# A change to a kernel

A Trainium2 kernel in raw Bass. Each change is traced through the code before it is run; then its result is given, and at the end why.

## The inputs

From the reference program:

~~~python
D_MODEL = 1024
BATCH = 1
SEQ = 1024
DEPTH = 2
GRID_W = 64
CTX_LEN = 256
MLA_HEADS = 8
MLA_NOPE = 64
MLA_ROPE = 32
MLA_V = 64
MLA_QK = MLA_NOPE + MLA_ROPE
MLA_WIDTH = MLA_HEADS * MLA_V
Q_RANK = 256
KV_RANK = 128
SC_WIDTH = 256
SC_K = 3
CF_WIDTH = 256
CF_K = 31
D_MIX = MLA_WIDTH + SC_WIDTH + CF_WIDTH
IN_SPLITS = (Q_RANK, KV_RANK, MLA_ROPE, MLA_WIDTH, SC_WIDTH, SC_WIDTH, SC_WIDTH, SC_WIDTH, 2 * CF_WIDTH, CF_WIDTH)
D_IN = Q_RANK + KV_RANK + MLA_ROPE + MLA_WIDTH + 4 * SC_WIDTH + 3 * CF_WIDTH
ROPE_THETA = 10000.0
Q_BLOCK = 128
EPS = 1e-6
LN_EPS = 1e-5
DEPTH_2 = 1
N_BRANCH = 3
BRANCH_WIDTH = 512
SSM_HEADS = 8
SSM_HEAD_DIM = 64
SSM_INNER = 512
SSM_GROUPS = 2
SSM_STATE = 128
SSM_CONV = 4
SSD_CHUNK = 128
SSM_XBC = SSM_INNER + 2 * SSM_GROUPS * SSM_STATE
SB_HEADS = 4
SB_HEAD_DIM = 128
SB_INNER = 512
SB_BLOCK = 128
GDN_HEADS = 4
GDN_HEAD_DIM = 128
GDN_INNER = 512
GDN_CONV = 4
GDN_CHUNK = 64
MOE_GROUPS = 4
EXPERTS_PER_GROUP = 8
N_EXPERTS = 32
def setup_inputs(seed=0):
    out = dict(first_inputs(seed))
    for name, value in second_inputs(seed + 1).items():
        if name != "x":
            out[name + "_2"] = value
    return out
def setup_inputs(seed=0):
    import zlib
    import numpy as np
    out = dict(_drawn_inputs(seed))
    spreads = {}
    factors = {'ctx': 4.997,
     'q_norm_w': 8.0,
     'kv_norm_w': 8.0,
     'q_head_norm_w': 8.0,
     'k_head_norm_w': 8.0,
     'cf_conv_b': 7.451,
     'cf_ln_w': 8.0,
     'cf_ln_b': 8.0,
     'cf_pw_b': 7.261,
     'b_ada_2': 3.131,
     'norm_mix_2': 8.0,
     'norm_ffn_2': 6.846,
     'ssm_conv_b_2': 33.77,
     'ssm_d_2': 64.0,
     'ssm_norm_2': 8.0,
     'sb_q_norm_2': 8.0,
     'sb_k_norm_2': 8.0,
     'gdn_a_log_2': 2.676,
     'gdn_norm_2': 8.0,
     'b_group_2': 25.211,
     'b_router_2': 8.0}
    for name, (base, spread) in spreads.items():
        noise = np.random.default_rng([zlib.crc32(name.encode()), seed]).standard_normal(out[name].shape)
        drawn = base * np.exp(spread * noise) if base else spread * noise
        out[name] = jnp.asarray(drawn.astype(out[name].dtype))
    for name, factor in factors.items():
        out[name] = (out[name] * factor).astype(out[name].dtype)
    return out
~~~

## The kernel

This version passes the check below. Parts that the changes do not touch are left out, as marked.

~~~python
from contextlib import ExitStack, contextmanager
import numpy as np
import concourse.bass as bass
from concourse import mybir
ALU = mybir.AluOpType
ACT = mybir.ActivationFunctionType
AX = mybir.AxisListType
F32 = mybir.dt.float32
F32R = mybir.dt.float32r
P = 128
D = 1024
DK = D // P
SEQ = 1024
CTX = 256
# ... lines 15 to 18 left out
HEADS, NOPE, ROPE, VD = 8, 64, 32, 64
QK = NOPE + ROPE
# ... lines 21 to 37 left out
def sbuf(nc, name, shape, dtype):
    return nc.sbuf_tensor(f"{name}_{nc.next_id()}", shape, dtype)
@contextmanager
def sbuf_views(nc, name, shape):
    with sbuf(nc, name, shape, F32) as plain:
        size = 4 * int(np.prod(shape[1:]))
        yield plain, nc.alloc_sbuf_tensor_at(f"{name}_r{nc.next_id()}", shape, F32R, offset=nc.sbuf_base - size)
def psum(nc, name, shape, dtype):
    return nc.psum_tensor(f"{name}_{nc.next_id()}", shape, dtype)
@contextmanager
def stage(nc, names):
# ... lines 49 to 66 left out
def vector_rows(a):
    tiles, rows = [0] * 4, []
# ... lines 69 to 72 left out
    def add_turned(name, tile, ap):
        row = tiles[tile]
        add(name, tile, ap, QK)
        half = ROPE // 2
# ... lines 77 to 107 left out
def load_vectors(nc, k, a):
    rows, tiles = vector_rows(a)
# ... lines 110 to 112 left out
        ps = es.enter_context(psum(nc, "vector_turned", [P, 4, P], F32))
        @block.gpsimd
        def _(pool):
            nc.gpsimd.memset(raw[:, :, :], 0.0).then_inc(s.cleared, 1)
            nc.gpsimd.memset(k.ones[:, :], 1.0).then_inc(s.cleared, 1)
        @block.sync
        def _(sp):
            sp.dma_start(k.mats[:, :, :], a.mats).then_inc(s.mats_in, 16)
            sp.dma_start(k.sel[:, :], a.sel).then_inc(s.sel_in, 16)
            sp.wait_ge(s.cleared, 2)
            for _, tile, row, n, ap, first, width in rows:
                sp.dma_start(raw[row:row + n, tile, first:first + width], ap).then_inc(s.rows_in, 16)
        @block.tensor
        def _(pe):
            pe.wait_ge(s.mats_in, 16)
            pe.wait_ge(s.sel_in, 16)
            pe.wait_ge(s.rows_in, 16 * len(rows))
            for t in range(4):
                last = nc.tensor.transpose(ps[:, t, :], raw[:, t, :], k.ident)
            last.then_inc(s.turned, 1)
        @block.scalar
        def _(act):
            act.wait_ge(s.turned, 1)
            nc.scalar.activation(k.vec[:, :, :], ps[:, :, :], ACT.Copy).then_inc(s.copied, 1)
# ... lines 137 to 141 left out
    for part in parts:
# ... lines 143 to 161 left out
def weight_ring(nc, name):
    with ExitStack() as es:
        s = es.enter_context(stage(nc, "ring_in0 ring_in1 ring_rounded ring_rest"))
        w = es.enter_context(nc.sbuf_tensor(f"{name}_w_{nc.next_id()}", [P, 2, DK, P], F32, side="right"))
        rest = nc.alloc_sbuf_tensor_at(f"{name}_r_{nc.next_id()}", [P, 2, DK, P], F32R, offset=nc.sbuf_top)
        hi = es.enter_context(nc.sbuf_tensor(f"{name}_hi_{nc.next_id()}", [P, 2, DK, P], F32R, side="right"))
# ... lines 168 to 189 left out
        ps = [es.enter_context(psum(nc, f"{name}_ps{t}", [P, 512], F32)) for t in range(per)]
# ... lines 191 to 205 left out
        def _(pool):
            for n in range(split_before, split_here):
                rest_half(nc, ring, pool, n)
# ... lines 209 to 239 left out
def split_gemm(nc, k, name, parts, blocks, extra=None, after=None):
# ... lines 241 to 244 left out
    with ExitStack() as es, stage(nc, names) as s, nc.Block() as block:
        w, rest = es.enter_context(sbuf_views(nc, f"{name}_w", [P, 2, DK, P]))
        hi = es.enter_context(sbuf(nc, f"{name}_hi", [P, 2, DK, P], F32R))
        ps = [es.enter_context(psum(nc, f"{name}_ps{t}", [P, 512], F32)) for t in range(per)]
# ... lines 249 to 252 left out
        def _(sp):
            sp.sem_inc(s.products, 2 * per)
            def load(g, slot, part, p, turn):
                for c in range(2):
                    sp.wait_ge(s.products, g * per + (per + (c + 1) * nb))
                    sp.dma_start(w[:, c, :, :], part[1](p)[:, :, c * P:(c + 1) * P]).then_inc(w_in[c], 16)
                if after:
                    after(sp, s, g)
            walk(sp, load)
        @block.gpsimd
        def _(pool):
            def split(g, slot, part, p, turn):
                for c in range(2):
                    pool.wait_ge(s.rounded, 2 * g + c + 1)
                    nc.gpsimd.tensor_tensor(rest[:, c, :, :], w[:, c, :, :], hi[:, c, :, :].bitcast(F32), ALU.subtract)\
                        .then_inc(s.split, 1)
            walk(pool, split)
# ... lines 270 to 284 left out
        def _(act):
            act.sem_inc(s.evacuated, per)
            def round_columns(g, c):
                act.wait_ge(w_in[c], 16 * g + 16)
                nc.scalar.activation(hi[:, c, :, :], w[:, c, :, :], ACT.Copy).then_inc(s.rounded, 1)
            def evacuate(g, slot, part, p, turn):
                if len(part) > 3:
                    part[3](act, s, g)
                for c in range(2):
                    for b in range(nb):
                        t = c * nb + b
                        act.wait_ge(s.products, g * per + (2 * per + t + 1))
                        part[2](p, c, b, ps[t][:, 0:blocks[b][1]], slot).then_inc(s.evacuated, 1)
# ... lines 298 to 304 left out
def gemm(nc, k, name, parts, rhs, widths, dk=DK, extra=None, slots=2):
# ... lines 306 to 308 left out
    with ExitStack() as es, stage(nc, names) as s, nc.Block() as block:
        w = es.enter_context(sbuf(nc, f"{name}_w", [P, slots, dk, 256], F32))
        ps = [es.enter_context(psum(nc, f"{name}_ps{t}", [P, 512], F32)) for t in range(per)]
# ... lines 312 to 315 left out
        def _(sp):
            sp.sem_inc(s.products, slots * per)
            def load(g, slot, part, p, turn):
                sp.wait_ge(s.products, (g + 1) * per)
                sp.dma_start(w[:, slot, :, :], part[1](p)).then_inc(w_in[slot], 16)
            walk(sp, load)
# ... lines 322 to 335 left out
        def _(act):
            act.sem_inc(s.evacuated, per)
            def evacuate(g, slot, part, p, turn):
                if len(part) > 3:
                    part[3](act, s, g)
                for c in range(2):
                    for b in range(nb):
                        t = c * nb + b
                        act.wait_ge(s.products, g * per + (slots * per + t + 1))
                        part[2](p, c, b, ps[t][:, 0:widths[b]], slot).then_inc(s.evacuated, 1)
# ... lines 346 to 353 left out
        def _(act):
            for i, name in enumerate(names):
                nc.scalar.activation(dst[:, :, i], col(k, name, 0, DK), ACT.Silu).then_inc(s.done, 1)
# ... lines 357 to 369 left out
        def _(dve):
            nc.vector.tensor_scalar(dst[:, :, :], mod[:, scale_at:scale_at + DK, :], 1.0, None, ALU.add)\
                .then_inc(s.plus_one, 1)
            dve.wait_ge(s.plus_one, 1)
            for i in range(2):
                nc.vector.tensor_tensor(dst[:, :, i], dst[:, :, i], col(k, norm, 0, DK), ALU.mult)\
                    .then_inc(s.scaled, 1)
def rms_modulate(nc, k, blocks, factor, mod, shift_at, kept=None, ring=None, columns=None, edges=()):
    src, dst = k.x, k.h
    names = "kept0 kept1 kept2 cleared squared summed logged root_ready scaled shifted rounded rest"
    with ExitStack() as es, stage(nc, names) as s, nc.Block() as block:
# ... lines 381 to 383 left out
        ps = [es.enter_context(psum(nc, f"rm_ps{i}", [P, 512], F32)) for i in range(2)]
        if kept is not None:
            @block.sync
            def _(sp):
                if ring:
                    for n in range(2):
                        load_half(sp, ring, n, columns)
                for i, (t0, w, _) in enumerate(blocks):
                    sp.dma_start(kept[:, :, t0:t0 + w], src[:, :, t0:t0 + w]).then_inc(s.all[i], 16)
                for i in range(len(blocks)):
                    sp.wait_ge(s.all[i], 16)
        @block.scalar
        def _(act):
            nc.scalar.preload_act_table_set(LN_EXP)
            def round_block(act, i):
                t0, w, which = blocks[i]
                act.wait_ge(s.all[i], 16)
                for j in range(DK):
                    act.wait_ge(s.scaled, i * DK + j + 1)
                    nc.scalar.activation(k.x_r[:, j, t0:t0 + w], dst[:, j, t0:t0 + w], ACT.Identity,
                                         bias=mod[:, shift_at + j, which:which + 1]).then_inc(s.rounded, 1)
# ... lines 405 to 427 left out
        def _(pe):
            for i, (t0, w, _) in enumerate(blocks):
                if i >= 2:
                    pe.wait_ge(s.logged, i - 1)
                for j in range(DK):
                    n = i * DK + j
                    pe.wait_ge(s.squared, n + 1)
                    nc.tensor.matmul(ps[i % 2][:, 0:w], k.ones[:, :], sq[n % 4][:, 0:w],
                                     start=j == 0, stop=j == DK - 1).then_inc(s.summed, 1)
        @block.vector
        def _(dve):
            def take_rest(i):
                t0, w, which = blocks[i]
                for j in range(DK):
                    dve.wait_ge(s.rounded, i * DK + j + 1)
                    nc.vector.scalar_tensor_tensor(k.h_r[:, j, t0:t0 + w], dst[:, j, t0:t0 + w],
                                                   mod[:, shift_at + j, which:which + 1],
                                                   k.x_r[:, j, t0:t0 + w].bitcast(F32), ALU.add, ALU.subtract)\
                        .then_inc(s.rest, 1)
# ... lines 447 to 458 left out
            def _(pool):
                for n in range(2):
                    rest_half(nc, ring, pool, n)
                ring.halves = 2
                for edge in edges:
                    nc.gpsimd.memset(edge, 0.0).then_inc(s.cleared, 1)
        if kept is None:
            @block.gpsimd
            def _(pool):
                for i, (t0, w, which) in enumerate(blocks):
                    for j in range(DK):
                        pool.wait_ge(s.scaled, i * DK + j + 1)
                        nc.gpsimd.tensor_scalar(dst[:, j, t0:t0 + w], dst[:, j, t0:t0 + w],
                                                mod[:, shift_at + j, which:which + 1], None, ALU.add)\
                            .then_inc(s.shifted, 1)
def turn_in(nc, k, dst, sources):
    tiles = [(ap[i * P:(i + 1) * P, :], t0 + i * P) for ap, t0 in sources for i in range(ap.shape[0] // P)]
    with ExitStack() as es, stage(nc, "in0 in1 turned copied") as s, nc.Block() as block:
        raw = [es.enter_context(sbuf(nc, f"ti_raw{i}", [P, D], F32)) for i in range(2)]
        ps = [es.enter_context(psum(nc, f"ti_ps{i}", [P, 4, P], F32)) for i in range(4)]
        row_in = (s.in0, s.in1)
        @block.sync
        def _(sp):
            for i, (ap, _) in enumerate(tiles):
                if i >= 2:
                    sp.wait_ge(s.turned, 2 * (i - 1))
                sp.dma_start(raw[i % 2][:, :], ap).then_inc(row_in[i % 2], 16)
        @block.tensor
        def _(pe):
            for i in range(len(tiles)):
                pe.wait_ge(row_in[i % 2], 16 * (i // 2 + 1))
                for h in range(2):
                    n = 2 * i + h
                    if n >= 4:
                        pe.wait_ge(s.copied, n - 3)
                    for q in range(4):
                        c = 4 * h + q
                        last = nc.tensor.transpose(ps[n % 4][:, q, :], raw[i % 2][:, c * P:(c + 1) * P], k.ident)
                    last.then_inc(s.turned, 1)
        @block.scalar
        def _(act):
            for i, (_, t0) in enumerate(tiles):
                for h in range(2):
                    n = 2 * i + h
                    act.wait_ge(s.turned, n + 1)
                    nc.scalar.activation(dst[:, 4 * h:4 * h + 4, t0:t0 + P], ps[n % 4][:, :, :], ACT.Copy)\
# ... lines 505 to 512 stand in the diff
        def _(pe):
            for i in range(n_tiles):
                t0 = t_first + i * P
# ... lines 516 to 522 stand in the diff
        @block.scalar
        def _(act):
            for i in range(n_tiles):
                if i >= 2:
                    act.wait_ge(stored[i % 2], 16 * (i // 2))
# ... lines 528 to 541 stand in the diff
    return ([] if blocks[0][0] == CTX else [(0, 0, CTX)]) + [(CTX, GAP, SEQ)]
def short_branch(nc, k, l, blocks, u, sc):
    def program(block, s, walk, prime):
        @block.vector
        def _(dve):
            step = Chain(dve, s.sc_step)
# ... lines 548 to 567 left out
def conv_branches(nc, k, l, w_in, cf_pw, blocks, u, sc, ring):
# ... lines 569 to 575 left out
    with ExitStack() as es:
# ... lines 577 to 583 left out
        ring_gemm(nc, k, "cf", ring, [(1, lambda p: cols_of(w_in, C_CF, p), to_places(u, PAD, ACT.Copy)),
# ... lines 585 to 618 left out
            def sb(n, shape):
                return es2.enter_context(sbuf(nc, n, shape, F32))
# ... lines 621 to 634 left out
            def _(pool):
                rest_half(nc, ring, pool, pending)
                ring.halves = pending + 1
            @block.sync
            def _(sp):
                sp.dma_start(pw[:, :, :], cf_pw.rearrange("(k p) n -> p k n", p=P)).then_inc(s.pw_in, 16)
# ... lines 641 to 705 left out
        t0, w, _ = blocks[b]
        return nc.scalar.activation(cq[:, c, t0:t0 + w], ps, ACT.Copy)
    def evac_kv(p, c, b, ps, slot):
        t0, w, _ = blocks[b]
# ... lines 710 to 721 left out
    for chunks, _ in items:
# ... lines 723 to 728 left out
        ps = [es.enter_context(psum(nc, f"ng_ps{i}", [P, 512], F32)) for i in range(2)]
# ... lines 730 to 763 left out
        def _(dve):
            for i, (chunks, _) in enumerate(items):
                dve.wait_ge(s.rooted, i + 1)
                for ap, weight in chunks:
                    nc.vector.scalar_tensor_tensor(ap, ap, weight, rt[i % 2][:, 0:ap.shape[1]], ALU.mult, ALU.mult)\
                        .then_inc(s.normed, 1)
def attention(nc, k, a, l, last, cq, ckv, kr, ahead):
    scale = float(QK) ** -0.5
    NT = T1 // P
# ... lines 773 to 806 left out
    whole, hi, rest = {"q": qt, "k": kt}, {"q": q_hi, "k": k_hi}, {"q": q_rest, "k": k_rest}
# ... lines 808 to 812 left out
    with ExitStack() as es, stage(nc, names) as s, nc.Block() as block:
        def sb(n, shape, dt=F32):
            return es.enter_context(sbuf(nc, n, shape, dt))
# ... lines 816 to 826 left out
        mx_r, ident_r = sb("mx_r", [P, NT], F32R), sb("ident_r", [P, P], F32R)
        S = [es.enter_context(psum(nc, f"scores{i}", [P, 512], F32)) for i in range(2)]
# ... lines 829 to 832 left out
        def squares_of(i):
            kind, _, w = made[i]
            return (sqk[i - first_k] if kind == "k" else sqq[i % 2])[0:QK, 0:w]
        @block.sync
        def _(sp):
            w_uq = a.w_uq[l].rearrange("(k p) (h n) -> p k h n", p=P, h=HEADS)
            half = ROPE // 2
# ... lines 840 to 851 left out
        def _(pool):
            once = Chain(pool, s.set_once)
            one = k.ones[QK:QK + 1, 0:1].broadcast_to([1, T1])
            once(nc.gpsimd.memset(mx[:, :, :], -1e30))
            for i in range(2):
                for row, value in ((k_hi, 1.0), (k_rest, 0.0), (q_rest, 0.0)):
                    once(nc.gpsimd.tensor_scalar(row[i][QK:QK + 1, :], one, value, None, ALU.mult))
            for i in range(2):
                once(nc.gpsimd.memset(vp[i][:, :, VD:2 * VD], 1.0))
        @block.tensor
        def _(pe):
            def project(g, i):
                kind, t0, w = made[i]
# ... lines 865 to 872 left out
                else:
                    if g == 0:
                        pe.wait_ge(s.q_in, 96)
                    rows = QK if t0 < CTX else P
# ... lines 877 to 976 left out
        def _(act):
            def square(g, i):
                kind = made[i][0]
                rows = NOPE if kind == "k" else QK
# ... lines 981 to 998 left out
            def round_made(g, i):
                kind, t0, w = made[i]
# ... lines 1001 to 1069 left out
        def _(dve):
            step = Chain(dve, s.rope_step)
            def scale_made(g, i):
                kind, t0, w = made[i]
# ... lines 1074 to 1097 left out
            def take_rest(g, i):
                kind, t0, w = made[i]
# ... lines 1100 to 1184 left out
def project_residual(nc, k, name, w, src, src_r, blocks, mod, gate_at, kept, sums=None):
# ... lines 1186 to 1191 left out
    with ExitStack() as es, stage(nc, names) as s, nc.Block() as block:
        wt, rest = es.enter_context(sbuf_views(nc, f"{name}_w", [P, 4, DK, P]))
        hi = es.enter_context(sbuf(nc, f"{name}_hi", [P, 4, DK, P], F32R))
        ps = [es.enter_context(psum(nc, f"{name}_ps{t}", [P, 512], F32)) for t in range(per)]
# ... lines 1196 to 1260 left out
        def _(act):
            def round_chunks(chunks):
                for j in chunks:
                    nc.scalar.activation(k.h_r[:, j, 0:total], src[:, j, :], ACT.Copy).then_inc(s.rounded, 1)
            round_chunks(range(early))
            for c in range(2):
                act.wait_ge(w_in[c], 16)
                nc.scalar.activation(hi[:, c, :, :], wt[:, c, :, :], ACT.Copy).then_inc(s.w_rounded, 1)
            round_chunks(range(early, DK))
# ... lines 1270 to 1346 left out
SMALL = DECAYS + GDN_HEADS
IDENT, UPTO, BEFORE, NEG_AFTER, NEG_FROM, NEG_ONES, LEVEL0 = range(7)
LEVELS = 7
SUB = 32
# ... lines 1351 to 1405 left out
        def _(act):
            for n, buf, chunk0 in convs:
                for c in range(chunk0, chunk0 + 2 * n):
                    nc.scalar.activation(buf[:, c, :], buf[:, c, :], ACT.Silu).then_inc(s.activated, 1)
def small_projections(nc, k, a):
    w_in = a.w_in_2[0].rearrange("(k p) n -> p k n", p=P)
    names = "loaded rounded rest wide_made wide_kept products x_step act_step"
    with ExitStack() as es, stage(nc, names) as s, nc.Block() as block:
        def sb(n, shape):
            return es.enter_context(sbuf(nc, n, shape, F32))
        w = sb("small_w", [P, DK, SMALL])
        w_hi, w_rest = (es.enter_context(sbuf(nc, n, [P, DK, SMALL], F32R)) for n in ("small_hi", "small_rest"))
# ... lines 1418 to 1422 left out
        ps = es.enter_context(psum(nc, "small_ps", [P, NT2, SMALL], F32))
# ... lines 1424 to 1475 left out
def delta_prepare(nc, k, v, d):
# ... lines 1477 to 1480 left out
    with ExitStack() as es, stage(nc, names) as s, nc.Block() as block:
        def sb(n, shape):
            return es.enter_context(sbuf(nc, n, shape, F32))
        def two(n):
            return [sb(f"{n}{i}", [P, H, P]) for i in range(2)]
# ... lines 1486 to 1493 left out
        def _(pool):
            nc.gpsimd.memset(zero[:, :], 0.0).then_inc(s.cleared, 1)
        @block.sync
        def _(sp):
            sp.wait_ge(s.cleared, 1)
            for image in (d.image0, d.image1):
                rows = image.rearrange("n (a b) -> (n a) b", b=512).rearrange("(g p) b -> p g b", p=P)
                sp.dma_start(rows, zero[:, :].unsqueeze(1).broadcast_to([P, rows.shape[1], 512])).then_inc(s.zeroed, 16)
            with nc.allow_non_contiguous_dma("the 32 by 32 blocks of the diagonal"):
                for c in range(NT2):
                    sp.wait_ge(s.mt_made, c + 1)
                    for b in range(P // SUB):
                        rows = slice(b * SUB, (b + 1) * SUB)
# ... lines 1507 to 1513 left out
        def _(pe):
# ... lines 1515 to 1517 left out
            def rows(i):
# ... lines 1519 to 1672 left out
        def _(sp):
            for c in range(NT2):
                if c >= 2:
                    sp.wait_ge(s.v0_made, c - 1)
                    sp.wait_ge(s.w_made, c - 1)
                for image, dst in ((d.image0, x0), (d.image1, x1)):
                    sp.dma_start(dst[c % 2][:, :, :], image[c * H:(c + 1) * H, :].rearrange("h (s t) -> s h t", t=P))\
                        .then_inc(x_in[c % 2], 16)
        @block.gpsimd
        def _(pool):
            nc.gpsimd.memset(st[0][:, :, :], 0.0).then_inc(s.state_set, 1)
# ... lines 1684 to 1861 left out
    d.image0, d.image1 = (nc.dram_tensor(f"gdn_image{i}", [NT2 * H, P * P], F32, kind="Internal").ap() for i in range(2))
# ... lines 1863 to 1871 left out
            def sb(n, shape):
                return es2.enter_context(sbuf(nc, n, shape, F32))
# ... lines 1874 to 1885 left out
            def _(dve):
                for c in range(4):
                    y = k.y[:, 8 + c, :]
                    nc.vector.tensor_tensor(y, y, v[:, c, :], ALU.mult).then_inc(s.gated, 1)
def stick_breaking(nc, k, a):
# ... lines 1891 to 1915 left out
    with ExitStack() as es, stage(nc, names) as s, nc.Block() as block:
        def sb(n, shape, dt=F32):
            return es.enter_context(sbuf(nc, n, shape, dt))
        mask = sb("sb_mask", [P, 2, P])
        mask_r, ident_r = sb("mask_r", [P, P], F32R), sb("ident_r", [P, P], F32R)
# ... lines 1921 to 1937 left out
        def w_rest(x):
            return k.x_r[:, :, x * P:(x + 1) * P]
        def w_hi(x):
# ... lines 1941 to 1961 left out
        def _(pool):
            for h in range(H):
                for x in range(2):
                    pool.wait_ge(w_in_sem[x], 16 * (h + 1))
                    nc.gpsimd.tensor_tensor(w_hi(x), w_raw(x), all_ones(k), ALU.mult).then_inc(s.split, 1)
                    pool.wait_ge(s.split, 4 * h + 2 * x + 1)
                    nc.gpsimd.tensor_tensor(w_rest(x), w_raw(x), w_hi(x).bitcast(F32), ALU.subtract).then_inc(s.split, 1)
# ... lines 1969 to 2214 left out
def scan_and_merge(nc, k, a, xbc_rows, merged_rows):
    H, G, HD = SSM_HEADS, SSM_GROUPS, SSM_HD
    R = H // G
    BK = 4
# ... lines 2219 to 2229 left out
    with ExitStack() as es:
# ... lines 2231 to 2234 left out
        with ExitStack() as es2, stage(nc, names) as s, nc.Block() as block:
            def sb(n, shape, dt=F32):
                return es2.enter_context(sbuf(nc, n, shape, dt))
# ... lines 2238 to 2250 left out
            w, rest = es2.enter_context(sbuf_views(nc, "merge_w", [P, 2, DK + BK, P]))
# ... lines 2252 to 2330 left out
            def _(pe):
# ... lines 2332 to 2359 left out
                def outputs(c):
# ... lines 2361 to 2367 left out
                    for h in range(H):
                        j, half = divmod(h, 2)
# ... lines 2370 to 2592 left out
FF = 512
FK = FF // P
# ... lines 2595 to 2599 left out
def route(nc, k, a, r):
    T, G, E, NB = NT2, N_GROUPS, PER_GROUP, N_BLOCKS
    names = ("loaded table_zero logits_made dve_step act_step onehot_ready ranks_made slots_ready scattered")
    with ExitStack() as es, stage(nc, names) as s, nc.Block() as block:
        def sb(n, shape, dt=F32):
            return es.enter_context(sbuf(nc, n, shape, dt))
# ... lines 2606 to 2635 left out
        def _(sp):
            loads = [(w[:, :, 0:G], a.w_group_2[0].rearrange("(k p) n -> p k n", p=P)),
                     (w[:, :, G:ROUTES], a.w_router_2[0].rearrange("(k p) n -> p k n", p=P)),
                     (bias[:, 0:G], a.b_group_2[0].partition_broadcast(P)),
                     (bias[:, G:ROUTES], a.b_router_2[0].partition_broadcast(P)),
                     (iotas[:, :], a.iotas)]
            for dst, src in loads:
                sp.dma_start(dst, src).then_inc(s.loaded, 16)
# ... lines 2644 to 2660 left out
        def _(act):
            step = Chain(act, s.act_step)
            act.wait_ge(s.dve_step, 3)
            step(nc.scalar.activation(ge[:, :, :], ge[:, :, :], ACT.Exp))
            act.wait_ge(s.dve_step, 21)
            step(nc.scalar.activation(m2[:, :], m2[:, :], ACT.Exp))
        @block.vector
        def _(dve):
# ... lines 2669 to 2711 left out
            step(V.tensor_scalar(tok[:, :, 3:4], ids, float(SEQ), None, ALU.add))
# ... lines 2713 to 2718 left out
            step(V.tensor_tensor(nb[:, :], bend[:, :], nb[:, :], ALU.subtract))
            step(V.tensor_tensor(nb[:, :], nb[:, :], experts_iota, ALU.subtract))
# ... lines 2721 to 2743 left out
        def _(pool):
            pool.memset(none[:, :], 2 * SEQ).then_inc(s.table_zero, 1)
# ... lines 2746 to 2758 left out
def experts(nc, k, a, r):
    w_gate, w_up, w_down = a.w_gate_2[0], a.w_up_2[0], a.w_down_2[0]
    FIXED, PIECES, RING = N_EXPERTS - 2, 8, 4
    def count(b, per, extra):
        turn, base = b
        return base * per + extra if turn is None else turn * (2 * per) + (base * per + extra)
    def later(b, than=0):
        return b[0] is not None or b[1] > than
    with ExitStack() as es:
        def sb(n, shape, dt=F32):
# ... lines 2769 to 2775 stand in the diff
                return [sb(f"{n}{u}", shape, dt) for u in range(2)]
            flat_h = k.h[:, :, :].rearrange("p a b -> p (a b)")
            wd = [flat_h[:, u * FK * D:(u + 1) * FK * D].rearrange("p (k n) -> p k n", n=D) for u in range(2)]
# ... lines 2779 to 2789 stand in the diff
            down_in, gathered, stored = (s.down_in0, s.down_in1), (s.gathered0, s.gathered1), (s.stored0, s.stored1)
            def weights(u, p, rest):
                plain, view = (r.wg[u], r.wg_r[u]) if p < 4 else (r.wu[u], r.wu_r[u])
                return (view if rest else plain)[:, 2 * (p % 4):2 * (p % 4) + 2, :]
            @block.sync
            def _(sp):
                with nc.allow_non_contiguous_dma("a column of indices to each block"):
                    sp.dma_start(idx[:, 0:N_BLOCKS, :], r.table.rearrange("(b p) o -> p b o", p=P)).then_inc(s.table_in, 16)
                def load(dst, src, e, sem):
                    sp.dma_start(dst, src[bass.ds(e, 1)].rearrange("o (k p) n -> p (o k) n", p=P)).then_inc(sem, 16)
                def load_up(b, u, e):
                    sp.wait_ge(s.used, count(b, 8, 4 - 2 * PIECES))
                    load(r.wg[u][:, :, :], w_gate, e, r.gate_in[u])
                    sp.wait_ge(s.used, count(b, 8, 8 - 2 * PIECES))
# ... lines 2804 to 2814 left out
                with sp.Fori(0, turns) as i:
# ... lines 2816 to 2819 left out
                    for u in range(2):
                        sp.wait_ge(s.d_made, count((i, FIXED + u), 2, -2))
                        load(wd[u], w_down, e[u], down_in[u])
            @block.gpsimd
            def _(pool):
                nc.gpsimd.memset(idx[:, N_BLOCKS:N_BLOCKS + 1, :], 2 * SEQ).then_inc(s.pad_set, 1)
                for u in range(2):
                    nc.gpsimd.memset(xb[u][:, :], 0.0).then_inc(s.pad_set, 1)
                pool.wait_ge(s.pad_set, 3)
                pool.wait_ge(s.table_in, 16)
                def gather(u, at):
                    pool.indirect_dma_start(xb[u][:, :], None, r.rows,
                                            bass.IndirectOffsetOnAxis(ap=at.bitcast(U32), axis=0),
                                            bounds_check=SEQ - 1, oob_is_err=False).then_inc(gathered[u], 16)
                def scatter(u, at):
                    pool.indirect_dma_start(r.out_rows, bass.IndirectOffsetOnAxis(ap=at.bitcast(U32), axis=0),
                                            yb[u][:, :], None, bounds_check=2 * SEQ - 1, oob_is_err=False)\
                        .then_inc(stored[u], 16)
                def listed(dst, block, which):
                    nc.gpsimd.tensor_copy(dst[:, :], idx[:, bass.ds(block, 1), which:which + 1].rearrange("p b o -> p (b o)"))\
                        .then_inc(s.ids_copied, 1)
                    pool.wait_ge(s.ids_copied, 1)
# ... lines 2842 to 2848 stand in the diff
                        scatter(b % 2, idx[:, b - 4, 1:2])
                turns = turns_of(pool)
                with pool.Fori(0, turns) as i:
# ... lines 2852 to 2858 stand in the diff
                        listed(sx[u], 2 * i + (FIXED - 3 + c), 1)
                        scatter(u, sx[u][:, :])
                for c in range(3):
                    u = (1 + c) % 2
                    pool.wait_ge(s.d_kept, count((turns, FIXED - 3 + c), 2, 2))
                    listed(sx[u], 2 * turns + (FIXED - 3 + c), 1)
                    scatter(u, sx[u][:, :])
                for u in range(2):
                    pool.wait_ge(stored[u], turns * 16 + 16 * (FIXED // 2))
                    pool.wait_ge(gathered[u], turns * 16 + 16 * (FIXED // 2 + 1 - u))
            @block.tensor
# ... lines 2870 to 2883 stand in the diff
                            pe.wait_ge(s.silu_done, count(b, 1, 0))
                        if p == 4 and later(b):
                            pe.wait_ge(s.mult_done, count(b, 1, 0))
                        pe.wait_ge(s.w_rest, count(b, PIECES, p + 1))
                        for jj in range(2):
                            j = 2 * (p % 4) + jj
                            m = split_matmul(nc, (gp if p < 4 else up)[:, :], (x_hi[:, j, :], x_rest[:, j, :]),
                                             (w_hi[:, p % RING, jj, :], weights(u, p, True)[:, jj, :]),
                                             start=j == 0, stop=j == DK - 1)
                        m.then_inc(s.used, 1)
                def turn_a(b, u):
                    pe.wait_ge(s.mult_done, count(b, 1, 1))
                    if later(b):
                        pe.wait_ge(s.a_kept, count(b, 1, 0))
                    for q in range(FK):
                        m = nc.tensor.transpose(ap[:, q, :], ab[u][:, q * P:(q + 1) * P], k.ident)
                    m.then_inc(s.a_made, 1)
                def down(b, u):
                    pe.wait_ge(s.a_kept, count(b, 1, 1))
                    pe.wait_ge(down_in[u], count(b, 8, 16 - 8 * u))
                    for half in range(2):
                        if later(b):
                            pe.wait_ge(s.d_kept, count(b, 2, half - 1))
                        for j in range(FK):
# ... lines 2908 to 2913 stand in the diff
                    if b:
                        turn_a((None, b - 1), 1 - b % 2)
                    turn_x((None, b + 1), 1 - b % 2)
                    if b:
                        down((None, b - 1), 1 - b % 2)
# ... lines 2919 to 2928 left out
            def _(act):
                def round_weights(b, u, p):
                    if p == 0:
                        act.wait_ge(r.gate_in[u], count(b, 8, 16 - 8 * u))
                    if p == 4:
                        act.wait_ge(r.up_in[u], count(b, 8, 16 - 8 * u))
                    if p >= RING or later(b):
                        act.wait_ge(s.used, count(b, PIECES, p - RING + 1))
# ... lines 2937 to 2944 stand in the diff
                    if later(b):
                        act.wait_ge(s.mult_done, count(b, 1, 0))
                    nc.scalar.activation(sg[:, :], gp[:, :], ACT.Silu).then_inc(s.silu_done, 1)
                def keep_a(b):
                    act.wait_ge(s.a_made, count(b, 1, 1))
# ... lines 2950 to 2955 stand in the diff
                def step(this, before, after, next_weights, u):
                    for p in range(4, 8):
                        round_weights(this, u, p)
                    gate(this)
                    if next_weights:
# ... lines 2961 to 2976 left out
            @block.vector
            def _(dve):
                def take_rest(b, u, p):
                    dve.wait_ge(s.w_hi, count(b, PIECES, p + 1))
                    nc.vector.tensor_tensor(weights(u, p, True), weights(u, p, False), w_hi[:, p % RING, :, :].bitcast(F32),
# ... lines 2982 to 2991 stand in the diff
                    if later(b, 1):
                        dve.wait_ge(s.a_made, count(b, 1, -1))
                    nc.vector.tensor_tensor(ab[u][:, :], up[:, :], sg[:, :], ALU.mult).then_inc(s.mult_done, 1)
                def keep_rows(b, u):
                    if later(b, 1):
                        dve.wait_ge(stored[u], count(b, 8, -8 * u))
                    for half in range(2):
                        dve.wait_ge(s.d_made, count(b, 2, half + 1))
                        nc.vector.tensor_copy(yb[u][:, half * 512:(half + 1) * 512], dp[half][:, :]).then_inc(s.d_kept, 1)
# ... lines 3001 to 3024 left out
def combine(nc, k, r, mod, gate_at, out):
    HELD = 4
    names = "spread_ready spread_made spread_kept in0 in1 in2 in3 weighed turned dve_step out_ready out0 out1"
    with ExitStack() as es, stage(nc, names) as s, nc.Block() as block:
        def sb(n, shape):
            return es.enter_context(sbuf(nc, n, shape, F32))
        ig = sb("gate_diag", [P, DK, P])
        gate = sb("gate_rows", [P, D])
        y = [sb(f"slot_rows{u}", [P, 2, D]) for u in range(HELD)]
        o = [sb(f"out_rows{u}", [P, D]) for u in range(2)]
        gps = [es.enter_context(psum(nc, f"gate_ps{i}", [P, 512], F32)) for i in range(2)]
        xps = [es.enter_context(psum(nc, f"x_ps{i}", [P, DK, P], F32)) for i in range(2)]
        rows_in, stored = (s.in0, s.in1, s.in2, s.in3), (s.out0, s.out1)
        @block.gpsimd
        def _(pool):
            for t in range(NT2):
                if t >= HELD:
                    pool.wait_ge(s.out_ready, t - HELD + 1)
                pool.dma_start(y[t % HELD][:, :, :], r.out_rows.rearrange("(i n) d -> n i d", i=2)[t * P:(t + 1) * P, :, :])\
                    .then_inc(rows_in[t % HELD], 16)
        @block.tensor
        def _(pe):
# ... lines 3047 to 3050 left out
            for t in range(NT2):
                if t >= 2:
                    pe.wait_ge(s.out_ready, t - 1)
                for c in range(DK):
                    m = nc.tensor.transpose(xps[t % 2][:, c, :], k.x[:, c, CTX + t * P:CTX + (t + 1) * P], k.ident)
                m.then_inc(s.turned, 1)
        @block.scalar
        def _(act):
            for h in range(2):
                act.wait_ge(s.spread_made, h + 1)
                nc.scalar.activation(gate[:, h * 512:(h + 1) * 512], gps[h][:, :], ACT.Copy).then_inc(s.spread_kept, 1)
            for t in range(NT2):
                first = y[t % HELD][:, 0, :]
                act.wait_ge(rows_in[t % HELD], 16 * (t // HELD + 1))
                nc.scalar.activation(first, first, ACT.Copy, scale=r.weight[:, 0, t:t + 1]).then_inc(s.weighed, 1)
        @block.vector
        def _(dve):
            nc.vector.tensor_tensor(ig[:, :, :], over_heads(k.ident, DK),
# ... lines 3069 to 3072 left out
            for t in range(NT2):
# ... lines 3074 to 3079 left out
                dve.wait_ge(s.turned, t + 1)
                if t >= 2:
                    dve.wait_ge(stored[u], 16 * (t // 2))
# ... lines 3083 to 3085 left out
        def _(sp):
            for t in range(NT2):
                sp.wait_ge(s.out_ready, t + 1)
                sp.dma_start(out[t * P:(t + 1) * P, :], o[t % 2][:, :]).then_inc(stored[t % 2], 16)
            for b in range(2):
# ... lines 3091 to 3097 stand in the diff
        def sb(n, shape, dt=F32):
            return es.enter_context(sbuf(nc, n, shape, dt))
        mod = k.mods[2]
        factor = sb("factor_2", [P, DK, 2])
        norm_factors(nc, k, factor, "norm_mix", mod, DK, 2)
        rms_modulate(nc, k, X_BLOCKS, factor, mod, 0, k.kept)
        with ExitStack() as es2:
# ... lines 3105 to 3107 left out
            k.y, k.y_r = es2.enter_context(sbuf_views(nc, "branches", [P, 12, SEQ]))
# ... lines 3109 to 3111 left out
            xbc_rows = nc.dram_tensor("xbc_rows", [SSM_CH // P, P, SEQ], F32, kind="Internal").ap()
            merged_rows = nc.dram_tensor("merged_rows", [DK, P, SEQ], F32, kind="Internal").ap()
            state_inputs(nc, k, a, xbc_rows)
            scan_and_merge(nc, k, a, xbc_rows, merged_rows)
        with ExitStack() as es2:
            s = es2.enter_context(stage(nc, "gate_in0 gate_in1 up_in0 up_in1"))
            r.gate_in, r.up_in = (s.gate_in0, s.gate_in1), (s.up_in0, s.up_in1)
            (r.wg, r.wg_r), (r.wu, r.wu_r) = (
                zip(*[es2.enter_context(sbuf_views(nc, f"{n}{u}", [P, DK, FF])) for u in range(2)]) for n in ("wg", "wu"))
# ... lines 3121 to 3126 left out
            turn_out(nc, k, k.h, CTX, r.rows)
# ... lines 3128 to 3131 left out
def shape_constants():
# ... lines 3133 to 3151 left out
    rows = SEQ // grid_w
    pos_r = np.repeat(np.arange(rows, dtype=np.float32), grid_w)
# ... lines 3154 to 3156 left out
    half = ROPE // 2
    rope = np.zeros((P, SEQ), np.float32)
    sel = np.zeros((ROPE, P), np.float32)
    for i in range(2):
        here = slice(NOPE + i * half, NOPE + (i + 1) * half)
        turned = slice(QK + i * half, QK + (i + 1) * half)
# ... lines 3163 to 3172 left out
        def sb(n, shape):
            return es.enter_context(sbuf(nc, n, shape, F32))
        k.ones = sb("ones", [P, P])
        k.mats = sb("mats", [P, N_MATS, P])
        k.ident = k.mats[:, IDENT, :]
# ... lines 3178 to 3187 left out
        k.h, k.h_r = es.enter_context(sbuf_views(nc, "h_t", [P, DK, T1]))
# ... lines 3189 to 3191 left out
            def _(pool):
                nc.gpsimd.memset(k.eps, EPS).then_inc(s.eps_set, 1)
                nc.gpsimd.memset(k.ln_eps, LN_EPS).then_inc(s.eps_set, 1)
# ... lines 3195 to 3210 left out
~~~

## The check

Each version is built for the chip and then run in the instruction-level simulator with its race detector on. The run must end, and the outputs must be finite and agree with the reference within bounds. A version can fail by a data race, a semaphore race, a deadlock, NaN or inf, wrong values, a read of memory that it has not written, or a refusal by the build. The simulator fills memory that was never written with NaN and refuses most reads of bytes that still belong to an earlier tile.

## Change 1, to the kernel above

~~~diff
--- before.py
+++ after.py
@@ -505,8 +505,8 @@
                         .then_inc(s.copied, 1)
 def turn_out(nc, k, src, t_first, out):
     n_tiles = SEQ // P
-    with ExitStack() as es, stage(nc, "turned copied out0 out1") as s, nc.Block() as block:
-        rows = [es.enter_context(sbuf(nc, f"to_rows{i}", [P, DK, P], F32)) for i in range(2)]
+    with ExitStack() as es, stage(nc, "turned rounded rest out0 out1") as s, nc.Block() as block:
+        rows = [es.enter_context(sbuf(nc, f"to_rows{i}", [P, 2, DK, P], F32R)) for i in range(2)]
         ps = [es.enter_context(psum(nc, f"to_ps{i}", [P, 4, P], F32)) for i in range(4)]
         stored = (s.out0, s.out1)
         @block.tensor
@@ -516,7 +516,7 @@
                 for h in range(2):
                     n = 2 * i + h
                     if n >= 4:
-                        pe.wait_ge(s.copied, n - 3)
+                        pe.wait_ge(s.rest, n - 3)
                     for q in range(4):
                         last = nc.tensor.transpose(ps[n % 4][:, q, :], src[:, 4 * h + q, t0:t0 + P], k.ident)
                     last.then_inc(s.turned, 1)
@@ -528,14 +528,24 @@
                 for h in range(2):
                     n = 2 * i + h
                     act.wait_ge(s.turned, n + 1)
-                    nc.scalar.activation(rows[i % 2][:, 4 * h:4 * h + 4, :], ps[n % 4][:, :, :], ACT.Copy)\
-                        .then_inc(s.copied, 1)
+                    nc.scalar.activation(rows[i % 2][:, 0, 4 * h:4 * h + 4, :], ps[n % 4][:, :, :], ACT.Copy)\
+                        .then_inc(s.rounded, 1)
+        @block.vector
+        def _(dve):
+            for i in range(n_tiles):
+                if i >= 2:
+                    dve.wait_ge(stored[i % 2], 16 * (i // 2))
+                for h in range(2):
+                    n = 2 * i + h
+                    dve.wait_ge(s.rounded, n + 1)
+                    nc.vector.tensor_tensor(rows[i % 2][:, 1, 4 * h:4 * h + 4, :], ps[n % 4][:, :, :],
+                                            rows[i % 2][:, 0, 4 * h:4 * h + 4, :].bitcast(F32), ALU.subtract).then_inc(s.rest, 1)
         @block.sync
         def _(sp):
             for i in range(n_tiles):
-                sp.wait_ge(s.copied, 2 * (i + 1))
-                sp.dma_start(out[i * P:(i + 1) * P, :], rows[i % 2][:, :, :].rearrange("p c t -> p (c t)"))\
-                    .then_inc(stored[i % 2], 16)
+                sp.wait_ge(s.rest, 2 * (i + 1))
+                sp.dma_start(out[i * P:(i + 1) * P, :],
+                             rows[i % 2][:, :, :, :].rearrange("p a c t -> p (a c t)").bitcast(F32)).then_inc(stored[i % 2], 16)
             for b in range(2):
                 sp.wait_ge(stored[b], 16 * (n_tiles // 2))
 def conv_segments(blocks):
@@ -2769,7 +2779,7 @@
             return es.enter_context(sbuf(nc, n, shape, dt))
         def turns_of(eng):
             return eng.value_load(r.block_expert[0:1, LOOPED:LOOPED + 1], min_val=1, max_val=LOOPED // 2)
-        names = ("table_in pad_set ids_copied down_in0 down_in1 gathered0 gathered1 xt_made x_hi x_rest w_hi w_rest "
+        names = ("table_in pad_set ident_made ids_copied down_in0 down_in1 gathered0 gathered1 xt_made x_hi x_rest w_hi w_rest "
                  "used silu_done mult_done a_made a_kept d_made d_kept stored0 stored1")
         with stage(nc, names) as s, nc.Block() as block:
             def two(n, shape, dt=F32):
@@ -2779,11 +2789,14 @@
             idx = sb("slot_tokens", [P, N_BLOCKS + 1, 2], I32)
             ix, sx = two("ix", [P, 1], I32), two("sx", [P, 1], I32)
             w_hi = sb("expert_hi", [P, RING, 2, FF], F32R)
-            xb = two("xb", [P, D])
+            xb1, xb1_r = es.enter_context(sbuf_views(nc, "xb1", [P, 2 * D]))
+            xb = [flat_h[:, 2 * FK * D:2 * FK * D + 2 * D], xb1]
+            xb_r = [k.h_r[:, :, :].rearrange("p a b -> p (a b)")[:, 2 * FK * D:2 * FK * D + 2 * D], xb1_r]
+            ident_r = sb("ident_r", [P, P], F32R)
             x_hi, x_rest = sb("x_hi", [P, DK, P], F32R), sb("x_rest", [P, DK, P], F32R)
             sg, at = sb("sg", [P, FF]), sb("abt", [P, FK, P])
             ab, yb = two("ab", [P, FF]), two("yb", [P, D])
-            xp = [es.enter_context(psum(nc, f"xp{i}", [P, 4, P], F32)) for i in range(2)]
+            xp = [es.enter_context(psum(nc, f"xp{i}", [P, 4, P], F32R)) for i in range(3)]
             ap = es.enter_context(psum(nc, "ap", [P, 4, P], F32))
             gp, up = (es.enter_context(psum(nc, n, [P, FF], F32)) for n in ("gp", "up"))
             dp = [es.enter_context(psum(nc, f"dp{i}", [P, 512], F32)) for i in range(2)]
@@ -2842,7 +2855,7 @@
                     pool.sem_clear(s.ids_copied)
                 for b in range(FIXED + 1):
                     if b >= 2:
-                        pool.wait_ge(s.xt_made, 2 * (b - 1))
+                        pool.wait_ge(s.xt_made, 4 * (b - 1))
                     gather(b % 2, idx[:, b, 0:1])
                     if b >= 4:
                         pool.wait_ge(s.d_kept, 2 * (b - 3))
@@ -2852,7 +2865,7 @@
                     for c in range(2):
                         b = (i, FIXED + 1 + c)
                         u = 1 - c
-                        pool.wait_ge(s.xt_made, count(b, 2, -2))
+                        pool.wait_ge(s.xt_made, count(b, 4, -4))
                         listed(ix[u], 2 * i + (FIXED + 1 + c), 0)
                         gather(u, ix[u][:, :])
                         pool.wait_ge(s.d_kept, count(b, 2, -6))
@@ -2870,14 +2883,18 @@
             def _(pe):
                 def turn_x(b, u):
                     pe.wait_ge(gathered[u], count(b, 8, 16 - 8 * u))
-                    for half in range(2):
-                        if later(b):
-                            pe.wait_ge(s.x_rest, count(b, 2, half - 1))
+                    for n in range(4):
+                        half, part = divmod(n, 2)
+                        if n == 3:
+                            pe.wait_ge(s.x_hi, count(b, 2, 1))
+                        elif later(b):
+                            pe.wait_ge(s.x_hi if n == 2 else s.x_rest, count(b, 2, 0))
                         for q in range(4):
-                            c = 4 * half + q
-                            m = nc.tensor.transpose(xp[half][:, q, :], xb[u][:, c * P:(c + 1) * P], k.ident)
+                            c = part * DK + 4 * half + q
+                            m = nc.tensor.transpose(xp[n % 3][:, q, :], xb_r[u][:, c * P:(c + 1) * P], ident_r[:, :])
                         m.then_inc(s.xt_made, 1)
                 def gate_up(b, u):
+                    pe.wait_ge(s.x_hi, count(b, 2, 2))
                     pe.wait_ge(s.x_rest, count(b, 2, 2))
                     for p in range(PIECES):
                         if p == 0 and later(b):
@@ -2908,6 +2925,7 @@
                             m = nc.tensor.matmul(dp[half][:, :], at[:, j, :], wd[u][:, j, half * 512:(half + 1) * 512],
                                                  start=j == 0, stop=j == FK - 1)
                         m.then_inc(s.d_made, 1)
+                pe.wait_ge(s.ident_made, 1)
                 turn_x((None, 0), 0)
                 for b in range(FIXED):
                     gate_up((None, b), b % 2)
@@ -2937,8 +2955,8 @@
                     nc.scalar.activation(w_hi[:, p % RING, :, :], weights(u, p, False), ACT.Copy).then_inc(s.w_hi, 1)
                 def round_x(b):
                     for half in range(2):
-                        act.wait_ge(s.xt_made, count(b, 2, half + 1))
-                        nc.scalar.activation(x_hi[:, 4 * half:4 * half + 4, :], xp[half][:, :, :], ACT.Copy)\
+                        act.wait_ge(s.xt_made, count(b, 4, 2 * half + 1))
+                        nc.scalar.activation(x_hi[:, 4 * half:4 * half + 4, :], xp[2 * half][:, :, :], ACT.Copy)\
                             .then_inc(s.x_hi, 1)
                 def gate(b):
                     act.wait_ge(s.used, count(b, PIECES, 4))
@@ -2950,6 +2968,7 @@
                     if later(b):
                         act.wait_ge(s.d_made, count(b, 2, 0))
                     nc.scalar.activation(at[:, :, :], ap[:, :, :], ACT.Copy).then_inc(s.a_kept, 1)
+                nc.scalar.activation(ident_r[:, :], k.ident, ACT.Copy).then_inc(s.ident_made, 1)
                 round_x((None, 0))
                 for p in range(4):
                     round_weights((None, 0), 0, p)
@@ -2982,10 +3001,9 @@
                                             ALU.subtract).then_inc(s.w_rest, 1)
                 def rest_x(b):
                     for half in range(2):
-                        dve.wait_ge(s.x_hi, count(b, 2, half + 1))
+                        dve.wait_ge(s.xt_made, count(b, 4, 2 * half + 2))
                         chunks = slice(4 * half, 4 * half + 4)
-                        nc.vector.tensor_tensor(x_rest[:, chunks, :], xp[half][:, :, :], x_hi[:, chunks, :].bitcast(F32),
-                                                ALU.subtract).then_inc(s.x_rest, 1)
+                        nc.vector.tensor_copy(x_rest[:, chunks, :], xp[1 - half][:, :, :]).then_inc(s.x_rest, 1)
                 def multiply(b, u):
                     dve.wait_ge(s.silu_done, count(b, 1, 1))
                     dve.wait_ge(s.used, count(b, PIECES, 8))
@@ -3091,7 +3109,7 @@
                 sp.wait_ge(stored[b], 16 * (NT2 // 2))
 def second_block(nc, k, a, out):
     r = named()
-    r.rows = nc.dram_tensor("token_rows", [SEQ, D], F32, kind="Internal").ap()
+    r.rows = nc.dram_tensor("token_rows", [SEQ, 2 * D], F32, kind="Internal").ap()
     r.table = nc.dram_tensor("slot_table", [N_BLOCKS * P, 2], I32, kind="Internal").ap()
     r.out_rows = k.slot_rows
     with ExitStack() as es:
~~~

### Trace

1. Hunks in order.
   - `turn_out` setup: `rows[i]` grows from [P, DK, P] F32 to [P, 2, DK, P] F32R; semaphores become `rounded`, `rest`.
   - `turn_out` tensor: the bank-reuse wait moves to `s.rest`.
   - `turn_out` scalar, vector, sync: ACT writes half 0, a new DVE loop writes half 1, and the DMA stores 2048 words a row.
   - `experts` names and buffers: `ident_made`; `xb[0]` in `k.h`, `xb[1]` in new views; `ident_r`; `xp` becomes three F32R banks.
   - `experts` gpsimd: `xt_made` waits count four per block.
   - `experts` tensor: `turn_x` makes four groups; `gate_up` waits on `x_hi` too; the `ident_made` wait.
   - `experts` scalar and vector: new counts and banks, the write of `ident_r`, and a copy in place of the subtraction.
   - `second_block`: `token_rows` is [SEQ, 2 * D].

2. `turn_out` banks. Can PE overwrite a bank still being read? At n=4 it waits `rest >= 1`. That increment follows DVE's read of ps[0], and DVE had waited `rounded >= 1`, so ACT's read of ps[0] is over as well. At n=15 it waits `rest >= 12`, which covers n=11 in bank 3. ACT and DVE never read one bank together, because DVE for n waits `rounded >= n+1`, by which time ACT is moving to another bank.

3. `turn_out` rows. Tile i=2 reuses rows[0]; ACT waits `stored[0] >= 16`, and DVE repeats that wait. The store of tile 0 waits `rest >= 2`, which implies `rounded >= 2`. Tile 7 waits `stored[1] >= 48`, the end of tile 5's store. The last waits are 64 on each side, four stores each. The subtraction has one PSUM input and one SBUF input, which the Trainium skill's PSUM page allows. The row order is (a c t): rounded values in columns 0..1023, rests in 1024..2047. Both sides of the DMA are F32 with 2048 words.

4. Does `xb[0]` collide with `wd`? `wd[0]` holds flat words 0..4095, `wd[1]` 4096..8191, and `xb[0]` 8192..10239. The line defining T1 is left out; CTX + SEQ = 1280 gives 8 * 1280 = 10240 words, an exact fit. `turn_out` reads `k.h` in an earlier Block and waits for its stores, and the printed `combine` reads `k.x`. No printed line in the experts block reads this tail of `k.h` under another meaning.

5. Who writes what PE reads through `xb_r`? The gpsimd memsets clear 2048 words of each buffer (`pad_set` reaches 3), then the gather lands in `xb[u]`. `xb1_r` is an alias at `nc.sbuf_base - size`, size 4 * 2048 = 8192 bytes, hence the same bytes as `xb1`. PE waits `gathered[u]`. The contents came from F32R writes in `turn_out`, or are zeros or old rows where an index is out of bounds. No instruction writes under the name `xb1_r`; whether the builder wants an F32R producer for it is not stated by the Trainium skill. The values themselves are already rounded.

6. Banks: xp 3, ap 1, gp and up 2, dp 2 make 8, all of PSUM. Each xp tile is 4 * 128 * 4 = 2048 bytes, one bank. The transposes have F32R data, identity and output, consistent with the skill's rule that a transpose writes the input dtype. `ident_r` is written by ACT before `ident_made`, and PE waits for 1.

7. `turn_x` for block 0: n=0 puts columns 0..3 (hi, half 0) in bank 0; n=1 columns 8..11 (rest, half 0) in bank 1; n=2 columns 4..7 (hi, half 1) in bank 2; n=3 columns 12..15 (rest, half 1) in bank 0. ACT reads xp[0] at `xt_made >= 1` and xp[2] at 3. DVE reads xp[1] at 2 and xp[0] at 4. Each reader gets the right data.

8. Reuse of those banks. n=3 waits `x_hi >= 1`, so ACT has left bank 0. For block 1, n=0 and n=1 wait `x_rest >= 2`, covering DVE's reads of banks 0 and 1; n=2 waits `x_hi >= 2`, covering bank 2; n=3 waits `x_hi >= 3`. For block 29 the numbers are 58, 58 and 59. No two engines meet in a bank.

9. DVE's wait on `x_hi` was removed. Could it now write `x_rest` while PE reads it? `rest_x(b+1)` waits `xt_made >= 4(b+1)+2`, and those transposes follow `gate_up(b)` on PE. The skill says MATMULs complete in program order, so the reads are over. `gate_up` now names both `x_hi` and `x_rest` at 2b+2, replacing the lost chain through DVE.

10. The gathers. Block 2 into xb[0] waits `xt_made >= 4`, all of block 0; block 30 waits 116, all of block 28. In the loop, (i=0, 31) gives 31 * 4 - 4 = 120, all of block 29; the next gives 124, and each turn adds 8. All match four increments a block.

11. Does the new wait inside `turn_x` make a cycle? PE in trip b runs gate_up(b), turn_a(b-1), turn_x(b+1), down(b-1). At n=3 it needs ACT's first half of round_x(b+1). If ACT runs keep_a(b-1) first, that needs turn_a(b-1), already issued, and `d_made >= 2(b-1)`, from down(b-2). Next weights p=3 need `used >= 8(b+1)`, given by gate_up(b). gate(b) needs `mult_done >= b`, which turn_a(b-1) already awaits. None needs down(b-1). At start, `ident_made` precedes round_x(0), so that chain moves.

12. The extra block: gathers reach index 30 + 2 * turns, one past the last computed. If PE transposed it while ACT did not round it, n=3 would hang. The loop bodies of PE and ACT are left out; `step(this, before, after, next_weights, u)` takes `after` apart from the weights, and nothing printed shows a mismatch.

13. Space: in experts, two 4096-byte `xb` tiles give way to one 8192-byte tile, plus 512 bytes for `ident_r`. `turn_out` adds 8 KiB while the later experts tiles are absent. The full total cannot be formed, and the growth is small.

14. Numerics: the old x_rest was the transposed value minus its rounding, stored as F32R. The new one is the same subtraction before the second transpose, which only moves rounded values. The result should agree.

15. Weighing: races and counts close on printed lines. What remains is a possible builder objection to an F32R operand filled by an F32 DMA, and the hidden loop tail. The riskiest new access is the n=3 transpose into bank 0, closed by `pe.wait_ge(s.x_hi, count(b, 2, 1))`. The forecast is that the version passes.

Verdict before the run: it passes the check (chance of passing: 75 in 100).

### Result

The version passed the check. It also gave the right result on a Trainium2 chip.

## Why change 1 passed

A near version failed with a data race:

~~~text
RaceCondition: Single-core race (core 0)
READ(x_hi_27321) without proper synchronization with prior op WRITE(x_hi_27321) which is Activation instruction #1969, but this READ is only synchronized with Activation instructions through #1968.
Prior Instruction I-31275 : ACT Activation wait:S[xt_made]>=7 out=[dt.float32r@x_hi_27321_set+512:[[1024, 128], [1, 512]]] in=[dt.float32r@xp2_27331_set:[[512, 128], [1, 512]], 0, 1, 0] func=ActivationFunctionType.Copy  update:S[x_hi]++1
[cut]
~~~

From that version to this one:

~~~diff
--- before.py
+++ after.py
@@ -2895,4 +2895,5 @@
                         m.then_inc(s.xt_made, 1)
                 def gate_up(b, u):
+                    pe.wait_ge(s.x_hi, count(b, 2, 2))
                     pe.wait_ge(s.x_rest, count(b, 2, 2))
                     for p in range(PIECES):
~~~

The most fragile place is PE's read of `x_hi` in `gate_up`. The old `rest_x` waited on `x_hi` before raising `x_rest`, so `x_rest >= 2b+2` also meant that ACT had finished both halves. The new `rest_x` waits only on `xt_made`. Its second half still implies ACT's first half, because the n=3 transposes waited `x_hi >= 2b+1`, but `x_rest` no longer implies ACT's second half. The added `pe.wait_ge(s.x_hi, count(b, 2, 2))` states that order directly.

The near version lacks exactly this line. The prior write in its message waits `xt_made >= 7`, which is 4 * 1 + 2 * 1 + 1: block 1, half 1, at offset 512 of `x_hi`. `turn_x` for block 1 had waited only `x_hi >= 3`, the first half, which fits a read ordered through Activation #1968 but not #1969. The message does not name the reader; it is likely a `split_matmul` of `gate_up` for block 1. Block 0 was covered in another way: ACT issues `round_x((None, 0))` before its first weights, and PE waits on `w_rest`, which follows `w_hi`.

The deciding rule comes from the code and the message: a wait covers another engine's write only if its chain of increments passes through that write or a later instruction of that engine.

The trace in hindsight. Step 9 decided it: it saw that the wait on `x_hi` had left DVE and that `gate_up` now names both semaphores at 2b+2, "replacing the lost chain through DVE". The near version's race confirms that finding. 

Steps 11 and 12 rested on left-out loop bodies for the order of ACT's work and the last block; step 4 rested on the left-out T1 and step 13 on a total it could not form. The pass settles for this version the doubts about the F32R view filled by an F32 DMA, about space and about a hang. The chip run also gave the right result.

To carry over. When a subtraction that read another engine's result becomes a plain copy and drops its wait, check every consumer that relied on the copy's semaphore to cover that other engine's write too.
